# A change to a kernel

A Trainium2 kernel in Tile. Each change is traced through the code before it is run; then its result is given, and at the end why.

## The inputs

From the reference program:

~~~python
D_MODEL = 1024
BATCH = 1
SEQ = 512
DEPTH = 2
CTX_LEN = 256
GRID_W = 64
N_MIXERS = 4
MIX_GDN, MIX_RET, MIX_GLA, MIX_HYENA = 0, 1, 2, 3
CHUNK = 64
EPS = 1e-6
D_FF = -(-8 * D_MODEL // (3 * 256)) * 256
H_A = D_MODEL // 128
DK_A = 128
DV_A = 128
QK_A = H_A * DK_A
V_A = H_A * DV_A
GDN_QKV = 2 * QK_A + V_A
GDN_CONV = 5
GDN_IN = GDN_QKV + V_A + 4 * H_A
H_R = D_MODEL // 256
DK_R = 256
DV_R = 512
QK_R = H_R * DK_R
V_R = H_R * DV_R
RET_IN = 2 * QK_R + 2 * V_R
ROPE_BASE = 10000.0
H_C = 4
DK_C = D_MODEL // 2 // H_C
DV_C = D_MODEL // H_C
QK_C = H_C * DK_C
V_C = H_C * DV_C
GLA_RANK = 16
GLA_GATE_NORM = 16.0
GLA_IN = 2 * QK_C + 2 * V_C + 2 * GLA_RANK
HY_ORDER = 2
HY_CONV = 3
HY_EMB = 33
HY_FF = 64
HY_TARGET = 1e-2
HY_FAST = 0.3
HY_SLOW = 1.5
kernel_name = 'hybrid_interleaved_diffusion_trunk'
~~~

The reference program's inputs, by name, type and shape:

~~~text
x: float32 [1, 512, 1024]
c: float32 [1, 1024]
ctx: float32 [1, 256, 1024]
c_ctx: float32 [1024]
ada_w: float32 [2, 1024, 6144]
ada_b: float32 [2, 6144]
norm1_g: float32 [2, 1024]
norm2_g: float32 [2, 1024]
ffn_w1: float32 [2, 1024, 2816]
ffn_w3: float32 [2, 1024, 2816]
ffn_w2: float32 [2, 2816, 1024]
gdn_w_in: float32 [1, 1024, 4128]
gdn_conv_w: float32 [1, 5, 3072]
gdn_a_log: float32 [1, 2, 8]
gdn_dt_bias: float32 [1, 2, 8]
gdn_norm_g: float32 [1, 128]
gdn_w_out: float32 [1, 1024, 1024]
ret_w_in: float32 [1, 1024, 6144]
ret_norm_g: float32 [1, 4, 512]
ret_w_out: float32 [1, 2048, 1024]
gla_w_in: float32 [0, 1024, 3104]
gla_gate_w2: float32 [0, 2, 16, 512]
gla_gate_b: float32 [0, 2, 512]
gla_norm_g: float32 [0, 256]
gla_w_out: float32 [0, 1024, 1024]
hy_w_in: float32 [0, 1024, 3072]
hy_conv_w: float32 [0, 3, 3072]
hy_ff_w1: float32 [0, 33, 64]
hy_ff_b1: float32 [0, 64]
hy_ff_w2: float32 [0, 64, 64]
hy_ff_b2: float32 [0, 64]
hy_ff_w3: float32 [0, 64, 2048]
hy_sin_freq: float32 [0, 64]
hy_skip: float32 [0, 2, 1024]
hy_w_out: float32 [0, 1024, 1024]
final_norm_g: float32 [1024]
~~~

## The kernel

This version passes the check below. Parts that the changes do not touch are left out, as marked.

~~~python
from contextlib import ExitStack
from itertools import chain
import numpy as np
import concourse.bass as bass
import concourse.tile as tile
from concourse import mybir
from concourse._compat import with_exitstack
F32 = mybir.dt.float32
# ... lines 9 to 14 stand in the diff
PSUM = bass.MemoryType.PSUM
D = 1024
KT = D // 128
NL = 512
NC = 256
NT = NL + NC
FF = 2816
# ... lines 22 to 36 stand in the diff
SCAN = [3, 5, 2, 2, 3, 3, 1, 3, 1, 2, 4, 2, 1, 3, 2, 2, 3, 2]
MERGE = [0, 9, 0, 0, 2, 1, 0, 2, 0, 8, 0, 2, 0, 0, 6, 0, 0, 0, 10, 1, 2, 0, 1, 8, 0, 2, 2, 1, 0, 0, 1, 0, 10, 6]
GDN_BUFS = dict(U=2, kq=2, cb=2, kt=2, E=2, gm=2, vt=2, sg=2, R=2, vd=2, vn=2, S0=2, S1=2)
class Trunk:
    def __init__(self, ctx, tc, a):
# ... lines 42 to 57 stand in the diff
        self.psp = self.pool(es, "ps" + name, 1, space=PSUM)
        self.pst = tags
    def load_const(self, name, dtype=F32):
        nc = self.nc
        t = self.const.tile(list(self.a[name].shape), F32, name="k_" + name)
        nc.sync.dma_start(out=t, in_=self.a[name])
        return t
    def consts(self):
        nc = self.nc
# ... lines 67 to 71 left out
        self.x, self.acc = {}, {}
        self.hkey = None
        self.xces = ExitStack()
        self.gains = self.load_const("gains")
        self.adab = self.load_const("ada_b")
        self.mod = [self.const.tile([128, 48, 2], F32, name=f"mod{i}") for i in range(2)]
        self.cv = self.const.tile([128, KT, 2], F32, name="cv")
    def load_x(self, pool):
        for st, name in ((C, "ctxT"), (L, "xT")):
# ... lines 81 to 83 left out
    def ps(self, cols=512, kind="g"):
        return self.psp.tile([128, 512], F32, tag=kind, name="ps" + kind, bufs=self.pst[kind])[:, :cols]
    def hilo(self, src, hi, lo):
        nc = self.nc
        nc.scalar.activation(out=hi, in_=src, func=AF.Copy)
        nc.vector.tensor_tensor(out=lo, in0=src, in1=hi.bitcast(F32), op=ALU.subtract)
    def weights(self, src, tiles=None, k=1024):
        nc = self.nc
        raw = self.raw.tile([128, 1024], F32, tag="raw", name="raw")
        self.wq.dma_start(out=raw[:, :k], in_=src)
        if tiles is None:
            wp = self.wps[self.nw % len(self.wps)]
            self.nw += 1
            tiles = [wp.tile([128, 1024], F32R, tag="w" + c, name="w" + c) for c in "hl"]
        hi, lo = tiles
        self.hilo(raw[:, :k], hi[:, :k], lo[:, :k])
        return hi, lo
    def mm(self, *args, **kw):
        ins = self.nc.tensor.matmul(*args, **kw)
        if self.strict:
            self.tc.keep_in_program_order(ins)
    def tr(self, out, in_, ident):
# ... lines 106 to 124 stand in the diff
        cut = lambda t, k: t[:, k * 128:(k + 1) * 128]
        self.gemm(ps, [tuple(cut(t, k) for t in w) for k in range(KT)], [tuple(t[:, a:b] for t in hk) for hk in h[st]])
        return ps
    def rsqrt(self, s, n, tag="rsq"):
        nc = self.nc
        y = self.small.tile([128, 16], F32, tag=tag + "_y", name="rsq_y")[:, :n]
        b = self.small.tile([128, 16], F32, tag=tag + "_b", name="rsq_b")[:, :n]
        nc.vector.tensor_scalar(out=y.bitcast(I32), in0=s.bitcast(I32), scalar1=1, scalar2=None,
                                op0=ALU.logical_shift_right)
        nc.vector.tensor_scalar(out=y.bitcast(I32), in0=y.bitcast(I32), scalar1=-1.0,
                                scalar2=float(0x5F3759DF), op0=ALU.mult, op1=ALU.add)
        for _ in range(3):
            nc.vector.scalar_tensor_tensor(out=b, in0=y, scalar=-0.5, in1=y, op0=ALU.mult, op1=ALU.mult)
            nc.vector.tensor_tensor(out=b, in0=b, in1=s, op=ALU.mult)
            nc.vector.scalar_tensor_tensor(out=y, in0=b, scalar=1.5, in1=y, op0=ALU.add, op1=ALU.mult)
        return y
    def ada_start(self, pool):
        nc = self.nc
        c = self.small.tile([128, KT, 2], F32, tag="c", name="c")
# ... lines 144 to 148 left out
    def ada_load(self, blk, pool):
        raws = []
        for grp in range(2):
            raw = pool.tile([128, 4, 256], F32, tag="raw", name="raw")
            self.nc.sync.dma_start(out=raw, in_=self.a["ada_w"][blk, grp])
            raws.append(raw)
        return blk, raws
    def ada_flow(self, blocks):
        blocks = list(blocks)
        ahead = self.ada_load(blocks.pop(0), self.raw)
        while ahead:
            work, ahead = ahead, None
            for free in self.ada_steps(*work):
                if free and blocks:
                    ahead = self.ada_load(blocks.pop(0), self.raw)
                yield
    def ada_rows(self, pool, cols):
        nc = self.nc
# ... lines 167 to 187 stand in the diff
        for n in range(2):
            for q in range(4):
                self.mm(ps[32 * q:32 * q + 32, :], lhsT=self.cT[:, n * 4 + q, :], rhs=raws[n][:, q, :],
                        start=n == 0, stop=n == 1, tile_position=(0, 32 * q))
            yield n == 1
        if early:
            ev = early.tile([128, 512], F32, tag="t", name="adaev", bufs=2)[:, :256]
            nc.scalar.activation(out=ev, in_=ps, func=AF.Copy)
        else:
            ev = self.tmp.tile([128, 512], F32, tag="t", name="adaev")[:, :256]
            nc.vector.tensor_copy(out=ev, in_=ps)
        yield
        pt = self.ps(256, "x")
        for s in range(2):
            self.tr(pt[:, s * 128:(s + 1) * 128], ev[:, s * 128:(s + 1) * 128], self.ident)
        m = self.mod[0][:, blk * 2:blk * 2 + 2, :]
        nc.vector.tensor_reduce(
            out=m, in_=pt.rearrange("p (s g r) -> p s r g", s=2, g=8)[:, :, 0:2, :],
            axis=AX.X, op=ALU.add)
        b = self.adab[:, 0, blk * 2:blk * 2 + 2].unsqueeze(2).to_broadcast([128, 2, 2])
        nc.vector.tensor_tensor(out=m, in0=m, in1=b, op=ALU.add)
        yield
    def mod_scale(self, layer, which, a=0, b=KT):
        nc = self.nc
        if not a:
            self.hkey = (layer, which)
            self.h = {C: [], L: []}
            self.scale = self.const.tile([128, KT, 2], F32, name=f"A{layer}{which}")
        n = 1 if layer and which else 2
        sc = self.mod[layer][:, 24 * which + 8 + a:24 * which + 8 + b, :n]
        g = self.gains[:, 2 * layer + which, a:b].unsqueeze(2).to_broadcast([128, b - a, n])
# ... lines 219 to 231 stand in the diff
                eng = nc.gpsimd if st == C else nc.vector
                eng.tensor_scalar(out=t, in0=x, scalar1=sc, scalar2=sh, op0=ALU.mult, op1=ALU.add)
                eng.tensor_tensor(out=lo, in0=t, in1=hi.bitcast(F32), op=ALU.subtract)
        return self.h
    def rstd(self, unit, kind="x", early=None):
        nc = self.nc
        mm = nc.tensor.matmul
        st, lo, hi = unit
        n = hi - lo
        nb = n // 128
        ps = self.ps(2 * nb, "x")
        square = lambda out, k: nc.scalar.activation(out=out, in_=self.x[st][:, k, lo:hi], func=AF.Square)
        sums = lambda sq, b, **kw: mm(ps[:, 2 * b:2 * b + 2], lhsT=sq[:, b * 128:(b + 1) * 128],
                                      rhs=self.ones[:, 0:2], **kw)
        new = lambda name, tag="t": early.tile([128, 512], F32, tag=tag, name=name, bufs=2)[:, :n]
        if early:
            acc = new("sqacc", "a")
            square(acc, 0)
            for k in range(1, KT):
                sq = new("sq")
                square(sq, k)
                nc.vector.tensor_tensor(out=acc, in0=acc, in1=sq, op=ALU.add)
        else:
            acc = self.acc[st][:, lo:hi]
        for b in range(nb):
            sums(acc, b, start=True, stop=True)
        s = self.small.tile([128, 16], F32, tag="rms_s", name="rms_s")[:, :nb]
        nc.vector.tensor_scalar(out=s, in0=ps.rearrange("p (b t) -> p b t", t=2)[:, :, 0], scalar1=1.0 / D,
                                scalar2=EPS, op0=ALU.mult, op1=ALU.add)
        r = self.rsqrt(s, nb)
        rb = self.ps(n, kind)
        for b in range(nb):
            dg = self.small.tile([128, 128], F32, tag="diag", name="diag", bufs=2)
            nc.vector.tensor_scalar(out=dg, in0=self.ident, scalar1=r[:, b:b + 1], scalar2=None, op0=ALU.mult)
            mm(rb[:, b * 128:(b + 1) * 128], lhsT=self.ones, rhs=dg, start=True, stop=True)
        if early:
            for k in range(KT):
                xk = self.x[st][:, k, :]
                nc.vector.tensor_tensor(out=xk, in0=xk, in1=rb, op=ALU.mult)
        return rb
    def norm_mod(self, layer, which, units):
        nc = self.nc
        if self.hkey != (layer, which):
            self.mod_scale(layer, which)
        h, scale = self.h, self.scale
        for unit in units:
            st, a, b = unit
            rb = self.rstd(unit)
            s = 1 - st
            for k in range(KT):
                if len(h[st]) == k:
                    h[st].append(self.htile(st, k))
                t = self.tmp.tile([128, 512], F32, tag="t", name="ht")[:, :b - a]
                hi, lo = (v[:, a:b] for v in h[st][k])
                nc.vector.tensor_tensor(out=t, in0=self.x[st][:, k, a:b], in1=rb, op=ALU.mult)
                nc.scalar.activation(out=t, in_=t, func=AF.Identity, scale=scale[:, k, s:s + 1],
                                     bias=self.mod[layer][:, 24 * which + k, s:s + 1])
                self.hilo(t, hi, lo)
    def add_x(self, layer, which, unit, m, ps, src=None, dst=None, squares=False):
        st, a, b = unit
        x = self.x[st][:, m, a:b] if dst is None else dst
        self.nc.vector.scalar_tensor_tensor(
            out=x, in0=ps, scalar=self.mod[layer][:, 24 * which + 16 + m, 1 - st:2 - st],
            in1=x if src is None else src, op0=ALU.mult, op1=ALU.add)
        if squares:
            acc = self.acc[st][:, a:b]
            sq = acc if m == 0 else self.tmp.tile([128, 512], F32, tag="t", name="sq")[:, :b - a]
            self.nc.scalar.activation(out=sq, in_=x, func=AF.Square)
            if m:
                self.nc.vector.tensor_tensor(out=acc, in0=acc, in1=sq, op=ALU.add)
    def up(self, w1, w3, h, unit, g):
        nc = self.nc
        st, a, b = unit
        pa = self.proj(w1, h, unit)
        pb = self.proj(w3, h, unit)
        sl = self.tmp.tile([128, 512], F32, tag="t", name="silu")[:, :b - a]
        nc.scalar.activation(out=sl, in_=pa, func=AF.Silu)
        nc.vector.tensor_tensor(out=sl, in0=sl, in1=pb, op=ALU.mult)
        self.hilo(sl, *(t[:, a:b] for t in g))
    def ffn(self, layer, units, first, last, after):
        nc, tc = self.nc, self.tc
        with ExitStack() as es:
            self.psums(es, f"f{layer}", g=4, x=4)
            gp = self.pool(es, f"g{layer}")
            w2p = self.pool(es, f"w2{layer}")
            slot = lambda i: [w2p.tile([128, 1024], F32R, tag=f"w2{c}{i}", name="w2" + c) for c in "hl"]
            for q, (f0, f1) in enumerate(GROUPS):
                g = {(st, f): tuple(gp.tile([128, WIDTH[st]], F32R, tag=f"g{c}{st}{f % GSLOTS}", name="g" + c)
                                    for c in "hl") for f in range(f0, f1) for st, _, _ in units}
                w13 = lambda f: tuple(self.weights(self.a["w13"][layer, f, j],
                                                   slot(2 * (f - 1) + j) if q == 0 and f >= 1 else None)
                                      for j in range(2))
# ... lines 324 to 339 stand in the diff
                        for u in units:
                            self.up(*w, h, u, g[u[0], f])
                w2 = {f: self.weights(self.a["w2"][layer, f], slot(f - f0)) for f in range(f0, f1)}
                fs = range(f0, f1)
                ends = f1 == FT
                for i, u in enumerate(last if ends else units):
                    st, a, b = u
                    for m in range(KT):
                        if ends and i and m == P["lag"]:
                            after(last[0])
                        ps = self.ps(b - a)
                        cut = lambda t: t[:, m * 128:(m + 1) * 128]
# ... lines 352 to 363 stand in the diff
        rb = self.rstd(unit)
        for k in range(KT):
            t = self.x[L][:, k, a:b]
            nc.vector.scalar_tensor_tensor(out=t, in0=t, scalar=self.gains[:, 4, k:k + 1],
                                           in1=rb, op0=ALU.mult, op1=ALU.mult)
            nc.sync.dma_start(out=self.a["out"][:, k, a:b], in_=t)
    def gdn_consts(self, pool):
        nc = self.nc
        ut = pool.tile([128, 2, 128], F32, name="ut")
        nc.sync.dma_start(out=ut, in_=self.a["tri"][:, 2:4, :])
        self.ut = [ut[:, 0, :], ut[:, 1, :]]
        st = self.raw.tile([128, 1024], F32, tag="raw", name="raw").rearrange("p (a t) -> p a t", t=128)
        nc.sync.dma_start(out=st[:, 0:2, :], in_=self.a["tri"][:, 0:2, :])
        self.sl = []
        for d in range(2):
            t = pool.tile([128, 128], F32R, name=f"sl{d}")
            nc.scalar.activation(out=t, in_=st[:, d, :], func=AF.Copy)
            self.sl.append(t)
# ... lines 382 to 393 left out
    def gate_weights(self):
        raw = self.raw.tile([128, 1024], F32, tag="raw", name="raw")
        self.nc.sync.dma_start(out=raw[:, :256], in_=self.a["w_sc"])
        w = self.wps[0].tile([128, 1024], F32R, tag="wh", name="wsc")[:, :512]
        hi, lo = (w.rearrange("p (k g r) -> p k g r", g=2, r=32)[:, :, g, :] for g in range(2))
# ... lines 399 to 406 left out
    def gdn_gates(self, pool, h, w):
# ... lines 408 to 410 left out
        for st in (C, L):
# ... lines 412 to 414 left out
        sums = self.tmp.tile([128, 512], F32, tag="t", name="gsum")[:, :192]
# ... lines 416 to 428 left out
        tt, stt, ts = nc.vector.tensor_tensor, nc.vector.scalar_tensor_tensor, nc.vector.tensor_scalar
# ... lines 430 to 437 left out
        ts(out=u, in0=e, scalar1=1.0, scalar2=None, op0=ALU.add)
# ... lines 439 to 442 left out
        tt(out=lnf, in0=lnf, in1=u, op=ALU.mult)
        tt(out=gf, in0=gf, in1=lnf, op=ALU.subtract)
# ... lines 445 to 453 left out
        tt(out=fl(glo), in0=gf, in1=fl(ghi).bitcast(F32), op=ALU.subtract)
# ... lines 455 to 463 left out
        ts(out=fl(negc), in0=fl(egc), scalar1=-1.0, scalar2=None, op0=ALU.mult)
        nc.scalar.activation(out=fl(egl), in_=gc[:, 96:192], func=AF.Exp)
        tt(out=fl(bd), in0=gc[:, 96:192], in1=gc[:, 0:96], op=ALU.subtract)
        nc.scalar.activation(out=fl(bd), in_=fl(bd), func=AF.Exp)
        tt(out=fl(bd), in0=fl(bd), in1=fl(beta), op=ALU.mult)
        ts(out=fl(nb), in0=fl(beta), scalar1=-1.0, scalar2=None, op0=ALU.mult)
        self.gd = dict(beta=beta, g=g, ghi=ghi.bitcast(F32), glo=glo, egc=egc, negc=negc, egl=egl, bd=bd, nb=nb)
# ... lines 471 to 474 left out
        cut = lambda t, k: t[:, k * 128:(k + 1) * 128]
        for st in (C, L):
# ... lines 477 to 496 left out
    def conv(self, pb, t):
        nc, cw = self.nc, self.cw
        cb = self.new([128, 770], "cb")
        nc.scalar.activation(out=cb, in_=pb[:, 0:770], func=AF.Copy, scale=cw[:, t, 0:1])
        for j in range(1, 5):
            last = nc.vector.scalar_tensor_tensor(out=cb, in0=pb[:, j:j + 770], scalar=cw[:, t, j:j + 1], in1=cb,
                                                  op0=ALU.mult, op1=ALU.add)
        return cb, last.ins
# ... lines 505 to 511 left out
    def new(self, shape, tag, dt=F32):
        return self.wk.tile(shape, dt, tag=tag, name=tag, bufs=GDN_BUFS.get(tag, 1))
    def gdn_s1(self, z, h):
        nc = self.nc
        tt, ts = nc.vector.tensor_tensor, nc.vector.tensor_scalar
        act, tr = nc.scalar.activation, self.tr
        pg = lambda: self.ps(384, "x").rearrange("p (c t) -> p c t", t=128)
        new, hd = self.new, z["hd"]
        hooks = {n: [lambda: self.gates_b()] for n in P["gates"]} if hd == 0 else {}
        yield from self.lin(1, z, h, hooks, 0)
        kb, _ = self.conv(z["pb"], 8 + hd)
# ... lines 523 to 525 left out
            s = self.small.tile([128, 6], F32, tag="ks", name="ks")
# ... lines 527 to 577 left out
        qb, _ = self.conv(z["pb"], hd)
# ... lines 579 to 588 left out
        nc, gd, new, hd = self.nc, self.gd, self.new, z["hd"]
        mm = self.mm
# ... lines 591 to 608 left out
        nc, gd = self.nc, self.gd
        tt, stt, mm = nc.vector.tensor_tensor, nc.vector.scalar_tensor_tensor, self.mm
        px = lambda cols=512: self.ps(cols, "x")
        new, hd, kq, e = self.new, z["hd"], z["kq"], z["e"]
        col = lambda n, d, c: gd[n][:, d, c, hd:hd + 1]
# ... lines 614 to 631 left out
        nc, gd = self.nc, self.gd
        tt, stt = nc.vector.tensor_tensor, nc.vector.scalar_tensor_tensor
        act, mm = nc.scalar.activation, self.mm
        new, hd, kq, kt, vt, e, w = self.new, z["hd"], z["kq"], z["kt"], z["vt"], z["e"], self.w
        col = lambda n, d, c: gd[n][:, d, c, hd:hd + 1]
        oa = z["oa"] = new([128, 6, 128], "oa")
        s_ = {0: None, 1: None}
        order = ((0, 1, 2, 3, 4, 5), (1, 0, 5, 4, 3, 2))
# ... lines 640 to 694 left out
        new, oa, qe, sg = self.new, z["oa"], z["qe"], z["sg"]
# ... lines 696 to 705 left out
        for st in (C, L):
# ... lines 707 to 716 left out
        nc, new, hd, u = self.nc, self.new, z["hd"], z["u"]
# ... lines 718 to 736 left out
        blocks = t.rearrange("p (b k) -> p b k", b=2)[:, :, 0:128]
        return blocks.rearrange("p b (j i) -> p b j i", i=16)[:, :, :, 0:8]
    def gdn_inv16(self, z):
        nc, new, v, d2 = self.nc, self.new, z["v16"], self.dr2[z["hd"] % 2]
        tt, q1 = nc.vector.tensor_tensor, self.q1
# ... lines 742 to 744 left out
        vd, xd = self.diag8(v), self.diag8(x)
# ... lines 746 to 757 left out
        tt(out=t, in0=row(vf[:, 0:8, 8:16]), in1=colm(xf[:, 8:16, 8:16]), op=ALU.mult)
        reduce(b, t)
        tt(out=t, in0=row(xf[:, 0:8, 0:8]), in1=colm(b), op=ALU.mult)
# ... lines 761 to 767 left out
    def gdn_merge(self, z):
        nc, new, u, dx, w = self.nc, self.new, z["u"], z["dx"], self.w
        tt, act, mm = nc.vector.tensor_tensor, nc.scalar.activation, self.mm
# ... lines 771 to 829 left out
        lo, hi = slice(0, 64), slice(64, 128)
        ys = []
        for d in range(2):
            src, dst = (lo, hi) if d == 0 else (hi, lo)
            py = px(384).rearrange("p (c s) -> p c s", s=64)
            for c in range(6):
                mm(py[dst, c, :], lhsT=u[src, d, c, dst], rhs=wt[d][src, d, c, :], start=True, stop=True)
            ysb = new([128, 6, 64], f"ysb{d}")
            act(out=ysb[dst], in_=py[dst], func=AF.Copy)
            ys.append(ysb)
        yield M["y"]
        for d in range(2):
            src, dst = (lo, hi) if d == 0 else (hi, lo)
            pz = px(384).rearrange("p (c s) -> p c s", s=64)
            for c in range(6):
                mm(pz[src, c, :], lhsT=ys[d][dst, c, :], rhs=wf[d][dst, d, c, :], start=True, stop=True)
            act(out=w[src, d, :, dst], in_=pz[src], func=AF.Copy)
            for q in (lo, hi):
                act(out=w[q, d, :, q], in_=wf[d][q, d], func=AF.Copy)
    def gdn(self):
        nc, tc = self.nc, self.tc
# ... lines 851 to 859 stand in the diff
                wsc = self.gate_weights()
                aw = self.pool(x0s, "aw", P["aw"])
                for u in (UC, UL):
                    self.rstd(u, "g", early=x0)
                blocks = [self.ada_steps(*self.ada_load(b, aw), x0) for b in (0, 4, 1, 5, 2, 6, 3, 7)]
                self.order = [(0, 1), (0, 0), (1, 1), (0, 2), (1, 0), (0, 3), (1, 2), (1, 3)]
                self.order += [(i, j) for i in range(2, NH) for j in (1, 0, 2, 3)]
                self.wnext = self.weights(self.a["w_gdn"][self.order.pop(0)])
                self.pg = {u[0]: self.ps(u[2] - u[1], "x")[:64] for u in (UC, UL)}
                todo = []
                for n in range(9):
                    for steps in blocks[n:n + 1]:
                        for _ in range(3):
                            next(steps)
                    for steps in blocks[n - 1:n]:
                        for _ in steps:
                            pass
                    if n > 2 and n % 2 or n == 8:
                        ks = (n - 3, n - 2) if n % 2 else (6, 7)
# ... lines 879 to 897 left out
            ys = {st: [dp.tile([128, WIDTH[st]], F32, name=f"y{st}{k}") for k in range(KT)] for st in (C, L)}
            self.ylast = {}
            with ExitStack() as ws:
# ... lines 901 to 905 left out
                s1 = [self.gdn_s1(v, h) for v in z] + [tail, tail]
# ... lines 907 to 922 left out
                for i in range(NH):
# ... lines 924 to 928 left out
                    work = [[0, 0, self.gdn_out(z[i], ys)]]
                    if i + 1 < NH:
                        work.append([P["m"], 1, self.gdn_merge(z[i + 1])])
                    count = 0
                    pos = 0
                    while work:
                        w = min(work)
                        fill(i + 2, w[0] - pos)
                        pos = max(pos, w[0])
                        n = next(w[2], None)
                        if n is None:
                            work.remove(w)
                        elif w[1]:
                            w[0] = pos + MERGE[count]
                            count += 1
                        else:
                            w[0] = pos + n
                    if i == NH - 3:
                        fill(i + 2, 144 - taken[i + 2] - P["keep"])
# ... lines 948 to 954 stand in the diff
                out = self.gdn_out(z[NH - 1], ys)
                next(out)
                next(out, None)
                self.out_last(y)
                for m, u, ps in first:
# ... lines 960 to 974 stand in the diff
                        ps = ps[0]
                    else:
# ... lines 977 to 1016 stand in the diff
                ps = self.ps(u[2] - u[1])
# ... lines 1018 to 1024 stand in the diff
                            if count % P["ta"] == 0:
                                next(ada, None)
                            yield
            for u, ps in pss:
                self.add_x(0, 0, u, m, ps, src=self.part[u[0]][m], dst=self.part[u[0]][m])
        self.late = self.heads_out(ys, range(NH // 2, NH)), w
        for _ in ada:
            yield
    def rope(self, pool, ps, out):
        nc = self.nc
        tt = nc.vector.tensor_tensor
        t = [self.tmp.tile([128, 512], F32, tag="t", name="rope") for _ in range(2)]
        for i, (fa, fb, op) in enumerate(((0, 1, ALU.subtract), (1, 0, ALU.add))):
            tt(out=t[0], in0=ps[0], in1=self.cs[:, fa, :], op=ALU.mult)
            tt(out=t[1], in0=ps[1], in1=self.cs[:, fb, :], op=ALU.mult)
            nc.vector.tensor_tensor(out=t[0], in0=t[0], in1=t[1], op=op)
            self.hilo(t[0], *out[i])
            t = [self.tmp.tile([128, 512], F32, tag="t", name="rope") for _ in range(2)] if i == 0 else t
    def retention(self):
        nc, tc = self.nc, self.tc
        tt, stt, ts = nc.vector.tensor_tensor, nc.vector.scalar_tensor_tensor, nc.vector.tensor_scalar
        act, tr = nc.scalar.activation, nc.tensor.transpose
        with ExitStack() as es:
# ... lines 1048 to 1052 left out
            pair = lambda n, tag, bufs=1: tuple(
                rk.tile([128, n], F32R, tag=tag + p, name=tag + p, bufs=bufs) for p in "hl")
# ... lines 1055 to 1058 left out
            for hd in range(HR):
# ... lines 1060 to 1063 left out
                load = lambda j, n, *t: [self.weights(w[j + i], *(v[i] for v in t)) for i in range(n)]
# ... lines 1065 to 1109 left out
                for j in range(len(toks)):
                    ahead = scores(j + 1) if j < 5 else None
# ... lines 1112 to 1127 left out
                def gate(t):
                    sg = rk.tile([128, 512], F32, tag="sg", name="sg", bufs=2)
                    act(out=sg, in_=self.proj(self.weights(w[8 + t]), h, UL), func=AF.Silu)
                    return sg
                sgs = [gate(t) for t in range(2)]
                for t in range(4):
# ... lines 1134 to 1136 left out
                    yf = self.tmp.tile([128, 512], F32, tag="t", name="yf")
                    stt(out=yf, in0=ps, scalar=ng[:, hd, t:t + 1], in1=sgs[t], op0=ALU.mult, op1=ALU.mult)
                    ty = rk.tile([128, 1024], F32R, tag=f"y{t}", name="y")
                    y.append((ty[:, :512], ty[:, 512:]))
                    self.hilo(yf, *y[t])
                    if t < 2:
                        sgs.append(gate(t + 2))
                wo = [self.weights(w[12 + p]) for p in range(4)]
                for u in (UL,) if hd < HR - 1 else (UA, UB):
                    for m in range(KT):
                        if u == UB and m == P["lag"]:
                            self.norm_mod(1, 1, (UA,))
                        ps = self.ps(u[2] - u[1])
                        cut = lambda t, k: t[:, (m % 2) * 512 + k * 128:(m % 2) * 512 + (k + 1) * 128]
                        self.gemm(ps, [tuple(cut(t, k) for t in wo[m // 2]) for k in range(4)],
                                  [tuple(t[:, u[1]:u[2]] for t in yk) for yk in y])
                        self.add_x(1, 0, u, m, ps, squares=hd == HR - 1)
# ... lines 1154 to 1160 stand in the diff
def kernel_body(ctx: ExitStack, tc: tile.TileContext, a: dict):
    Trunk(ctx, tc, a).run()
def fm(a):
    return np.ascontiguousarray(a.T.reshape(KT, 128, -1).transpose(1, 0, 2))
def constants():
    f = np.float32
    o = {"ident": np.eye(128, dtype=f)}
    r = np.arange(128)
    t, j = r[:, None], r[None, :]
# ... lines 1170 to 1177 left out
    pos = np.arange(NL)
# ... lines 1179 to 1193 left out
def layouts(inp):
    o = constants()
    col = lambda g: np.asarray(g).reshape(-1, KT, 128).transpose(2, 0, 1)
# ... lines 1197 to 1220 left out
    wo = inp["ret_w_out"][0].reshape(HR, 4, 128, 4, 2, 128).transpose(0, 3, 2, 4, 1, 5).reshape(HR, 4, 128, 1024)
# ... lines 1222 to 1239 left out
~~~

## The check

Each version is built for the chip and then run in the instruction-level simulator with its race detector on. The run must end, and the outputs must be finite and agree with the reference within bounds. A version can fail by a data race, a semaphore race, a deadlock, NaN or inf, wrong values, a read of memory that it has not written, or a refusal by the build. The simulator fills memory that was never written with NaN and refuses most reads of bytes that still belong to an earlier tile. Tile gives a tile its slot at its first write; tiles of one tag take their slots in the order in which the code first writes them, while other ready work may be reordered; a deadlock over slots is found when the kernel is built. The race detector takes semaphore waits and drains, with what follows from them, as order. Queue order serves between TensorE's matmuls and transposes, except in the row-tile case below; on another engine it does not order a compute instruction's write after an earlier compute instruction's read, whatever the distance. It also counts as data races, when nothing orders them, two engines on one PSUM bank and 32-partition quadrant, reads included; two matmuls from different row tiles of one tiling mode into one bank and quadrant; and two Pool instructions in which different Q7 cores both read or both write the same 16 partitions, the cores being counted from each operand's start partition. A wait on an engine's compute instruction covers its earlier compute instructions. Most reads of SBUF or PSUM bytes last written under another tensor's name are refused, padding included.

## Change 1, to the kernel above

~~~diff
--- before.py
+++ after.py
@@ -9,6 +9,7 @@
 F32R = mybir.dt.float32r
 I32 = mybir.dt.int32
 U8 = mybir.dt.uint8
+BF16 = mybir.dt.bfloat16
 AF = mybir.ActivationFunctionType
 ALU = mybir.AluOpType
 AX = mybir.AxisListType
@@ -22,15 +23,24 @@
 FT = FF // 128
 EPS = 1e-6
 C, L = 0, 1
+J = 2
+HALF = NT // 2
 WIDTH = {C: NC, L: NL}
 UC, UL, UA, UB = (C, 0, NC), (L, 0, NL), (L, 0, NL // 2), (L, NL // 2, NL)
-OFF = {C: 0, L: NC}
+U1, U2 = (J, 0, HALF), (J, HALF, NT)
+OFF = {C: 0, L: NC, J: 0}
+PIECES = {U1: ((C, 0, NC), (L, NC, HALF)), U2: ((L, HALF, NT),)}
+PAIRS = FT // 2
+EARLY = 2
+DOWN = ((0, 6), (6, 12), (12, 17), (17, 22))
+ADA = [(0, c) for c in range(42, 48)] + [(1, c) for c in range(48)]
+ADA = ADA[:26], ADA[26:]
 NH = 8
 HR = 4
 GROUPS = ((0, 3), (3, 7), (7, 11), (11, 14), (14, 18), (18, 22))
 GSLOTS = 6
 PEB = 21
-TICK = 4
+TICK = 11
 H = dict(ktr=20, qsq=32, dec=14, ds=3, gram=31, vtr=44, invh=40)
 M = dict(a=10, y=5, z=12, z3=11, per=6, py=1)
 P = dict(ta=3, gates=(4, 5, 19), d0=20, nl=2, nr=1, lag=2, g0=30, aw=12, pro=((0, 72), (1, 36), (0, 36), (1, 36), (0, 12), (-1, 0), (0, 24), (1, 17)), out=49, m=1, e6=6, ahead=2, keep=30)
@@ -42,16 +52,18 @@
         self.ctx, self.tc, self.nc, self.a = ctx, tc, tc.nc, a
         pool = lambda name, bufs, **kw: self.pool(ctx, name, bufs, **kw)
         self.const = pool("const", 1)
+        self.dp = ctx.enter_context(tc.tile_pool(name="dp", bufs=1, space=bass.MemoryType.DRAM))
         self.tmp = pool("tmp", 4)
         self.small = pool("small", 4)
-        self.hp = pool("hp", 1)
-        self.raw = pool("raw", 3)
-        self.wps = [pool("wp", 3)]
-        self.nw = 0
         self.wq = self.nc.sync
         self.strict = False
-        self.side, self.ticks, self.done = None, 0, 0
+        self.side, self.ticks = None, 0
         self.consts()
+    def work(self, es):
+        self.hp = self.pool(es, "hp")
+        self.raw = self.pool(es, "raw", 3)
+        self.wps = [self.pool(es, "wp", 3)]
+        self.nw = 0
     def pool(self, es, name, bufs=1, **kw):
         return es.enter_context(self.tc.tile_pool(name=name, bufs=bufs, reuse_waits="tile", **kw))
     def psums(self, es, name, **tags):
@@ -106,19 +118,20 @@
         ins = self.nc.tensor.transpose(out, in_, ident)
         if self.strict:
             self.tc.keep_in_program_order(ins)
-    def mm3(self, ps, w, r, first, last):
+    def mm3(self, ps, w, r, first, last, **kw):
         mm = self.mm
-        mm(ps, lhsT=w[0], rhs=r[0], start=first, stop=False)
-        mm(ps, lhsT=w[0], rhs=r[1], start=False, stop=False)
-        mm(ps, lhsT=w[1], rhs=r[0], start=False, stop=last)
+        mm(ps, lhsT=w[0], rhs=r[0], start=first, stop=False, **kw)
+        mm(ps, lhsT=w[0], rhs=r[1], start=False, stop=False, **kw)
+        mm(ps, lhsT=w[1], rhs=r[0], start=False, stop=last, **kw)
+    def tick(self):
+        self.ticks += 1
+        if self.side and self.ticks % TICK == 0:
+            next(self.side, None)
     def gemm(self, ps, ws, rs):
         n = len(ws)
         for k in range(n):
             self.mm3(ps, ws[k], rs[k], k == 0, k == n - 1)
-            if self.side and rs[k][0].shape[-1] == NL:
-                self.ticks += 1
-                if self.ticks % TICK == 0:
-                    next(self.side, None)
+            self.tick()
     def proj(self, w, h, unit):
         st, a, b = unit
         ps = self.ps(b - a)
@@ -167,21 +180,15 @@
         cb = pool.tile([128, 2, D], F32, name="crow")
         nc.sync.dma_start(out=cb, in_=self.a["cR"].unsqueeze(0).to_broadcast([128, 2, D]))
         nc.scalar.activation(out=cb, in_=cb, func=AF.Silu)
-        self.done = 0
         for layer, col in cols:
             raw = pool.tile([128, D], F32, tag="raw", name="raw")
             nc.sync.dma_start(out=raw, in_=self.a["ada_t"][48 * layer + col - 2 * PEB])
             for v in range(1 if layer == 0 or col < 16 else 0, -1, -1):
-                part = self.adab[:, layer, col:col + 1]
-                for i in range(2):
-                    q = slice(512 * i, 512 * i + 512)
-                    out = self.tmp.tile([128, 512], F32, tag="t", name="prod") if v else raw[:, q]
-                    acc = self.mod[layer][:, col, v:v + 1] if i else self.small.tile([128, 1], F32, tag="dot", name="dot")
-                    nc.vector.tensor_tensor_reduce(out=out, in0=raw[:, q], in1=cb[:, v, q], scale=1.0, scalar=part,
-                                                   op0=ALU.mult, op1=ALU.add, accum_out=acc)
-                    part = acc
-                    yield
-            self.done += 1
+                out = self.tmp.tile([128, 512], F32, tag="t", name="prod").bitcast(BF16) if v else raw
+                nc.vector.tensor_tensor_reduce(out=out, in0=raw, in1=cb[:, v, :], scale=1.0,
+                                               scalar=self.adab[:, layer, col:col + 1], op0=ALU.mult, op1=ALU.add,
+                                               accum_out=self.mod[layer][:, col, v:v + 1])
+                yield
     def ada_steps(self, blk, raws, early=None):
         nc = self.nc
         ps = self.ps(256, "x")
@@ -219,13 +226,22 @@
         nc.vector.scalar_tensor_tensor(out=self.scale[:, a:b, :n], in0=sc, scalar=1.0, in1=g, op0=ALU.add, op1=ALU.mult)
     def htile(self, st, k):
         return tuple(self.hp.tile([128, WIDTH[st]], F32R, tag=f"h{c}{st}{k}", name="h" + c) for c in "hl")
+    def jtile(self, k, name="h"):
+        return tuple(self.hp.tile([128, NT], F32R, tag=f"h{c}{k}", name=name + c) for c in "hl")
+    @staticmethod
+    def cut(pair, unit):
+        st, a, b = unit
+        return tuple(t[:, OFF[st] + a:OFF[st] + b] for t in pair)
     def norm_early(self, ks):
         nc = self.nc
         self.mod_scale(0, 0, ks[0], ks[-1] + 1)
+        for k in ks:
+            pair = self.jtile(k)
+            for u in (UC, UL):
+                self.h[u[0]].append(self.cut(pair, u))
         for st, a, b in (UC, UL):
             for k in ks:
-                hi, lo = pair = self.htile(st, k)
-                self.h[st].append(pair)
+                hi, lo = self.h[st][k]
                 t = self.tmp.tile([128, 512], F32, tag="t", name="ht")[:, :b]
                 x, sc, sh = self.x[st][:, k, :], self.scale[:, k, 1 - st:2 - st], self.mod[0][:, k, 1 - st:2 - st]
                 nc.scalar.activation(out=hi, in_=x, func=AF.Identity, scale=sc, bias=sh)
@@ -324,16 +340,11 @@
                 if q == 0:
                     ws = [w13(f) for f in range(f0, f1)]
                     h = self.h
-                    if not layer:
-                        cols = [(0, c) for c in range(2 * PEB, 48)] + [(1, c) for c in range(48)]
-                        self.side = self.ada_rows(self.pool(es, "ar", 1), cols)
                     for i, u in enumerate(first):
                         for f in range(f0, f1):
                             if not i and f == P["nl"]:
                                 self.norm_mod(layer, 1, first[1:])
                             self.up(*ws[f], h, u, g[u[0], f])
-                    while self.side and self.done < 48 - 2 * PEB:
-                        next(self.side)
                 else:
                     for f in range(f0, f1):
                         w = w13(f)
@@ -352,12 +363,201 @@
                         self.gemm(ps, [tuple(cut(t) for t in w2[f]) for f in fs],
                                   [tuple(t[:, a:b] for t in g[st, f]) for f in fs])
                         self.add_x(layer, 1, u, m, ps, squares=ends)
-                    if ends and not i:
-                        for _ in self.side or ():
-                            pass
-                        self.side = None
-            if layer:
-                after(last[1])
+            after(last[1])
+    def norm_half(self, unit, blocks):
+        nc = self.nc
+        _, a, b = unit
+        rb = self.rstd(unit)
+        for k in range(KT):
+            x = self.xj[:, k, a:b]
+            nc.vector.tensor_tensor(out=x, in0=x, in1=rb, op=ALU.mult)
+            for st, lo, hi in PIECES[unit]:
+                v = self.xj[:, k, lo:hi]
+                nc.scalar.activation(out=v, in_=v, func=AF.Identity, scale=self.scale[:, k, 1 - st:2 - st],
+                                     bias=self.mod[0][:, 24 + k, 1 - st:2 - st])
+        part = lambda half, up, q: self.xj[:, 4 * up + 2 * q:4 * up + 2 * q + 2, HALF * half:HALF * half + HALF]
+        def keep(name, q, src):
+            hi, lo = (t[:, 2 * q:2 * q + 2, :] for t in blocks[name])
+            self.hilo(src, hi, lo)
+        if unit == U1:
+            for name, up in (("11", 0), ("21", 1)):
+                for q in range(2):
+                    keep(name, q, part(0, up, q))
+            return
+        new = lambda name: self.tt.tile([128, 2, HALF], F32, tag=name, name=name, bufs=2)
+        tt = lambda o, x, y: nc.vector.tensor_tensor(out=o, in0=x, in1=y, op=ALU.subtract)
+        t = []
+        for q in range(2):
+            t1, t2 = new("t1"), new("t2")
+            tt(t1, part(1, 0, q), part(0, 0, q))
+            tt(t2, part(1, 1, q), t1)
+            keep("t2", q, t2)
+            t.append((t1, t2))
+        for q in range(2):
+            t3 = new("t3")
+            tt(t3, part(1, 1, q), part(1, 0, q))
+            keep("t3", q, t3)
+        for q in range(2):
+            keep("t1", q, t[q][0])
+        for q in range(2):
+            t4 = new("t3")
+            tt(t4, part(0, 1, q), t[q][1])
+            keep("t4", q, t4)
+        for q in range(2):
+            keep("22", q, part(1, 1, q))
+    def up_pairs(self, es):
+        nc = self.nc
+        tt = nc.vector.tensor_tensor
+        add, sub = ALU.add, ALU.subtract
+        late = self.pool(es, "late")
+        rp = self.pool(es, "r8", 4)
+        bp = self.pool(es, "blk")
+        wr = self.pool(es, "wr", 5)
+        up = self.pool(es, "upk")
+        blk = lambda p, n: tuple(p.tile([128, 4, HALF], F32R, tag=n + c, name="b" + n + c) for c in "hl")
+        blocks = {n: blk(late, n) for n in ("t2", "t3", "t1", "t4", "22")}
+        blocks |= {n: blk(bp, n) for n in ("11", "21")}
+        self.mod_scale(0, 1)
+        raws = {}
+        def load(f):
+            raws[f] = rp.tile([128, 2, 1024], F32, tag="r", name="raw")
+            nc.sync.dma_start(out=raws[f], in_=self.a["w13"][0, f].rearrange("j p c -> p j c"))
+        def conv(src):
+            w = tuple(wr.tile([128, 2, 512], F32R, tag="w" + c, name="w" + c) for c in "hl")
+            self.hilo(src, *w)
+            return w
+        def product(ps, w, name, more=False):
+            bh, bl = blocks[name]
+            for j in range(2):
+                o = ps[:, j, 0:HALF]
+                for k in range(4):
+                    self.mm3(o, tuple(t[:, j, k * 128:(k + 1) * 128] for t in w), (bh[:, k, :], bl[:, k, :]),
+                             k == 0 and not more, k == 3, skip_group_check=True)
+                    self.tick()
+        bank = lambda: self.psp.tile([128, 2, 512], F32, tag="g", name="psg", bufs=3)
+        two = lambda ps: ps[:, :, 0:HALF]
+        new = lambda tag, n=1: up.tile([128, 2, HALF], F32, tag=tag, name=tag, bufs=n)
+        def gate(sa, sb, f, unit):
+            s = self.tmp.tile([128, 512], F32, tag="t", name="silu")[:, :HALF]
+            nc.scalar.activation(out=s, in_=sa, func=AF.Silu)
+            g = up.tile([128, HALF], F32, tag="go", name="go", bufs=3)
+            tt(out=g, in0=s, in1=sb, op=ALU.mult)
+            nc.sync.dma_start(out=self.gd[f][:, unit[1]:unit[2]], in_=g)
+        def first(i):
+            a = bank()
+            product(a, conv(raws[2 * i][:, :, 0:512]), "11")
+            p1 = new("p1", 2)
+            nc.scalar.activation(out=p1, in_=two(a), func=AF.Copy)
+            return a, p1
+        def second(i, a):
+            product(a, conv(raws[2 * i][:, :, 512:1024]), "21", True)
+            gate(a[:, 0, 0:HALF], a[:, 1, 0:HALF], 2 * i, U1)
+        def sums(i):
+            r, q = raws[2 * i], raws[2 * i + 1]
+            sp = lambda: up.tile([128, 2, 512], F32, tag="s", name="s", bufs=3)
+            s1, s2, s3 = sp(), sp(), sp()
+            pt = nc.gpsimd.tensor_tensor
+            pt(out=s1, in0=q[:, :, 0:512], in1=q[:, :, 512:1024], op=add)
+            pt(out=s2, in0=s1, in1=r[:, :, 0:512], op=sub)
+            pt(out=s3, in0=r[:, :, 0:512], in1=q[:, :, 0:512], op=sub)
+            return s1, s2, s3
+        def rest(i, a, p1, mid=None):
+            r, q = raws[2 * i], raws[2 * i + 1]
+            s1, s2, s3 = sums(i)
+            b = bank()
+            product(b, conv(s2), "t2")
+            u2 = new("u2")
+            tt(out=u2, in0=two(b), in1=p1, op=add)
+            if mid:
+                mid()
+            product(b, conv(s3), "t3", True)
+            u3 = new("u3")
+            tt(out=u3, in0=two(b), in1=p1, op=add)
+            s4 = up.tile([128, 2, 512], F32, tag="s", name="s", bufs=3)
+            nc.gpsimd.tensor_tensor(out=s4, in0=r[:, :, 512:1024], in1=s2, op=sub)
+            c = bank()
+            product(c, conv(s1), "t1")
+            tt(out=u3, in0=two(c), in1=u3, op=add)
+            gate(u3[:, 0, :], u3[:, 1, :], 2 * i + 1, U2)
+            product(b, conv(q[:, :, 512:1024]), "t4", True)
+            tt(out=p1, in0=two(b), in1=p1, op=add)
+            gate(p1[:, 0, :], p1[:, 1, :], 2 * i + 1, U1)
+            product(c, conv(s4), "22", True)
+            tt(out=u2, in0=two(c), in1=u2, op=add)
+            gate(u2[:, 0, :], u2[:, 1, :], 2 * i, U2)
+        for i in range(EARLY):
+            load(2 * i)
+        self.norm_half(U1, blocks)
+        begun = [first(i) for i in range(EARLY)]
+        with ExitStack() as ts:
+            self.tt = self.pool(ts, "tt")
+            self.norm_half(U2, blocks)
+        self.xjes.close()
+        for i in range(EARLY):
+            second(i, begun[i][0])
+        ar = self.pool(es, "ar", 1)
+        self.side = self.ada_rows(ar, ADA[0])
+        for i in range(PAIRS):
+            if i < EARLY:
+                load(2 * i + 1)
+                rest(i, *begun[i])
+            else:
+                load(2 * i)
+                load(2 * i + 1)
+                a, p1 = first(i)
+                rest(i, a, p1, lambda: second(i, a))
+    def down_groups(self, es):
+        nc = self.nc
+        gp = self.pool(es, "gd")
+        w2p = self.pool(es, "w2d")
+        self.raw = self.pool(es, "rawd", 3)
+        x = {L: self.pool(self.ctx, "xl", side="right"), C: self.pool(self.xces, "xc", side="right")}
+        for st in (C, L):
+            self.x[st] = x[st].tile([128, KT, WIDTH[st]], F32, name=f"x{st}")
+            self.acc[st] = x[st].tile([128, WIDTH[st]], F32, name=f"acc{st}")
+        self.side = self.ada_rows(self.pool(es, "ar2"), ADA[1])
+        slot = lambda f: [w2p.tile([128, 1024], F32R, tag="w2" + c, name="w2" + c, bufs=9) for c in "hl"]
+        for n, (f0, f1) in enumerate(DOWN):
+            fs = range(f0, f1)
+            g, w2 = {}, {}
+            for f in fs:
+                t = gp.tile([128, NT], F32, tag="gr", name="graw", bufs=2)
+                nc.sync.dma_start(out=t, in_=self.gd[f])
+                g[f] = tuple(gp.tile([128, NT], F32R, tag="g" + c, name="g" + c, bufs=9) for c in "hl")
+                self.hilo(t, *g[f])
+                w2[f] = self.weights(self.a["w2"][0, f], slot(f))
+                if n == 0 and f == f0:
+                    for k in range(KT):
+                        for st in (C, L):
+                            nc.sync.dma_start(out=self.x[st][:, k, :],
+                                              in_=self.xd[k][:, OFF[st]:OFF[st] + WIDTH[st]])
+            ends = f1 == FT
+            order = [(u, m) for u in (U1, U2) for m in range(KT)] if ends else \
+                    [(u, m) for m in range(KT) for u in (U1, U2)]
+            for u, m in order:
+                ps = self.ps(HALF)
+                self.gemm(ps, [tuple(t[:, m * 128:(m + 1) * 128] for t in w2[f]) for f in fs],
+                          [tuple(t[:, u[1]:u[2]] for t in g[f]) for f in fs])
+                for st, lo, hi in PIECES[u]:
+                    v = (st, lo - OFF[st], hi - OFF[st])
+                    self.add_x(0, 1, v, m, ps[:, lo - u[1]:hi - u[1]], squares=ends)
+    def side_rest(self):
+        for _ in self.side:
+            pass
+        self.side = None
+    def ffn0(self):
+        self.gd = [self.dp.tile([128, NT], F32, name=f"gd{f}") for f in range(FT)]
+        with ExitStack() as es:
+            self.psums(es, "f0", g=3, x=2)
+            self.up_pairs(es)
+            self.side_rest()
+        with ExitStack() as ps:
+            self.psums(ps, "d0", g=6, x=2)
+            with ExitStack() as es:
+                self.down_groups(es)
+                self.side_rest()
+            self.work(self.ctx)
+            self.norm_mod(1, 0, (UC,))
     def final(self, unit):
         nc = self.nc
         st, a, b = unit
@@ -851,9 +1051,10 @@
         with ExitStack() as es:
             pool = lambda name, bufs, **kw: self.pool(es, name, bufs, **kw)
             self.psums(es, "g", g=2, x=6)
+            self.work(es)
             gk = pool("gk", 1)
             self.ada_start(gk)
-            dp = es.enter_context(tc.tile_pool(name="dp", bufs=1, space=bass.MemoryType.DRAM))
+            dp = self.dp
             with ExitStack() as x0s:
                 x0 = self.pool(x0s, "x0")
                 self.load_x({C: x0, L: x0})
@@ -948,7 +1149,7 @@
                     else:
                         fill(i + 2, P["e6"] if i == NH - 2 else 1000)
                 y, wo = self.late
-                first = [(m, u, self.ps(u[2] - u[1], "x")) for m in range(P["ahead"]) for u in (UC, UL)]
+                first = [(m, u, self.ps(u[2] - u[1], "x")) for m in range(P["ahead"]) for u in (U1, U2)]
                 for m, u, ps in first:
                     for k in range(3):
                         self.out_k(ps, wo[m], y, u, k, 0)
@@ -960,15 +1161,15 @@
                     self.out_k(ps, wo[m], y, u, 3, 0)
                 self.strict = False
                 self.wq = nc.sync
-            x = {L: self.pool(self.ctx, "xl", side="right"), C: self.pool(self.xces, "xc", side="right")}
-            for st in (C, L):
-                self.x[st] = x[st].tile([128, KT, WIDTH[st]], F32, name=f"x{st}")
-                self.acc[st] = x[st].tile([128, WIDTH[st]], F32, name=f"acc{st}")
-            wop = self.pool(es, "wo")
+            self.xjes = ExitStack()
+            xj = self.pool(self.xjes, "xj", side="right")
+            self.xj = xj.tile([128, KT, NT], F32, name="xj")
+            self.acc[J] = xj.tile([128, NT], F32, name="accj")
+            self.xd = [self.dp.tile([128, NT], F32, name=f"xd{k}") for k in range(KT)]
+            wop = self.pool(es, "wo", side="right")
             for m in range(P["ahead"], KT):
-                wo.append(self.gout(m, 1, None if m == P["ahead"] else
-                                    [wop.tile([128, 512], F32R, tag=f"o{c}{m}", name="wo") for c in "hl"]))
-            for u in (UC, UL):
+                wo.append(self.gout(m, 1, [wop.tile([128, 512], F32R, tag=f"o{c}{m}", name="wo") for c in "hl"]))
+            for u in (U1, U2):
                 for m in range(KT):
                     ps = [q for n, v, q in first if (n, v) == (m, u)]
                     if ps:
@@ -977,40 +1178,51 @@
                         ps = self.ps(u[2] - u[1])
                         for k in range(4):
                             self.out_k(ps, wo[m], y, u, k, 0)
-                    self.add_x(0, 0, u, m, ps, src=self.part[u[0]][m], squares=True)
-                    if u == UL and m == P["lag"]:
-                        self.norm_mod(0, 1, (UC,))
+                    self.add_j(u, m, ps)
+    def add_j(self, unit, m, ps):
+        nc = self.nc
+        _, a, b = unit
+        x, src = self.xj[:, m], self.part[J][m]
+        for st, lo, hi in PIECES[unit]:
+            nc.vector.scalar_tensor_tensor(out=x[:, lo:hi], in0=ps[:, lo - a:hi - a],
+                                           scalar=self.mod[0][:, 16 + m, 1 - st:2 - st], in1=src[:, lo:hi],
+                                           op0=ALU.mult, op1=ALU.add)
+        acc = self.acc[J][:, a:b]
+        sq = acc if m == 0 else self.tmp.tile([128, 512], F32, tag="t", name="sq")[:, :b - a]
+        nc.scalar.activation(out=sq, in_=x[:, a:b], func=AF.Square)
+        if m:
+            nc.vector.tensor_tensor(out=acc, in0=acc, in1=sq, op=ALU.add)
+        nc.sync.dma_start(out=self.xd[m][:, a:b], in_=x[:, a:b])
     def gout(self, m, half, tiles=None):
         return self.weights(self.a["w_gout"][m, :, 512 * half:512 * half + 512], tiles, 512)
     def out_k(self, ps, w, y, unit, k, first):
-        self.mm3(ps, tuple(t[:, k * 128:(k + 1) * 128] for t in w), y[unit[0]][k], k == first, k == 3)
+        self.mm3(ps, tuple(t[:, k * 128:(k + 1) * 128] for t in w), self.cut(y[k], unit), k == first, k == 3)
     def heads_out(self, ys, heads):
-        y = {C: [], L: []}
+        y = []
         for i, k in enumerate(heads):
-            raw = None
-            for st in (C, L):
-                pair = tuple(self.hp.tile([128, WIDTH[st]], F32R, tag=f"h{c}{st}{i}", name="y" + c) for c in "hl")
-                y[st].append(pair)
-                if k < NH - 1:
-                    if raw is None:
-                        raw = self.raw.tile([128, 1024], F32, tag="raw", name="raw")
-                    t = raw[:, OFF[st]:OFF[st] + WIDTH[st]]
-                    self.nc.gpsimd.dma_start(out=t, in_=ys[st][k])
-                    self.hilo(t, *pair)
+            y.append(self.jtile(i, "y"))
+            if k < NH - 1:
+                raw = self.raw.tile([128, 1024], F32, tag="raw", name="raw")
+                for u in (UC, UL):
+                    t = raw[:, OFF[u[0]]:OFF[u[0]] + WIDTH[u[0]]]
+                    self.nc.gpsimd.dma_start(out=t, in_=ys[u[0]][k])
+                    self.hilo(t, *self.cut(y[i], u))
         return y
     def out_last(self, y):
-        for st in (C, L):
-            self.hilo(self.ylast[st], *y[st][3])
+        for u in (UC, UL):
+            self.hilo(self.ylast[u[0]], *self.cut(y[3], u))
     def gdn_tail(self, ys):
         y = self.heads_out(ys, range(NH // 2))
-        self.part = {st: [] for st in (C, L)}
+        self.part = {st: [] for st in (C, L, J)}
         w = self.gout(0, 0)
         ada, count = self.ada_flow(range(8, PEB)), 0
         for m in range(KT):
+            t = self.hp.tile([128, NT], F32R, tag=f"h{'hl'[m // 4]}{4 + m % 4}", name="xp").bitcast(F32)
+            self.part[J].append(t)
             for st, name in ((C, "ctxT"), (L, "xT")):
-                t = self.hp.tile([128, WIDTH[st]], F32R, tag=f"h{'hl'[m // 4]}{st}{4 + m % 4}", name="xp").bitcast(F32)
-                self.nc.sync.dma_start(out=t, in_=self.a[name][:, m, :])
-                self.part[st].append(t)
+                v = t[:, OFF[st]:OFF[st] + WIDTH[st]]
+                self.nc.sync.dma_start(out=v, in_=self.a[name][:, m, :])
+                self.part[st].append(v)
             wm, w = w, self.gout(m + 1, 0) if m + 1 < KT else [self.gout(j, 1) for j in range(P["ahead"])]
             pss = []
             for u in (UC, UL):
@@ -1018,7 +1230,7 @@
                 pss.append((u, ps))
                 for k in range(4):
                     for j, (a, b) in enumerate(((0, 0), (0, 1), (1, 0))):
-                        self.mm(ps, lhsT=wm[a][:, k * 128:(k + 1) * 128], rhs=y[u[0]][k][b], start=k + j == 0,
+                        self.mm(ps, lhsT=wm[a][:, k * 128:(k + 1) * 128], rhs=self.cut(y[k], u)[b], start=k + j == 0,
                                 stop=k == 3 and j == 2)
                         if u == UL or (3 * k + j) % 2:
                             count += 1
@@ -1154,7 +1366,7 @@
             self.wps.pop()
     def run(self):
         self.gdn()
-        self.ffn(0, (UC, UL), (UC, UL), (UC, UL), lambda u: self.norm_mod(1, 0, (u,)))
+        self.ffn0()
         self.retention()
         self.ffn(1, (UL,), (UA, UB), (UA, UB), self.final)
 @with_exitstack
~~~

### Trace

1. Hunks in order.
 - Constants: `BF16`, joint stream `J` with `HALF` = 384, `PIECES`, `PAIRS` = 11, `ADA` split 26/28, `TICK` = 11.
 - `__init__`/`work`: `hp`, `raw`, `wps` become scoped pools; a DRAM pool `dp` stays open.
 - `mm3`/`tick`/`gemm`: keywords pass through; every k step ticks.
 - `ada_rows`: one 1024-wide reduce per column and `v`, with the v=1 scratch viewed as bf16.
 - `jtile`, `cut`, `norm_early`: 768-wide `h` tiles, cut per stream.
 - `ffn`: side work leaves; `after(last[1])` becomes unconditional.
 - New `norm_half`, `up_pairs`, `down_groups`, `ffn0`.
 - `gdn`, `add_j`, `out_k`, `heads_out`, `out_last`, `gdn_tail`: output in units U1, U2 into `xj`, copied to DRAM `xd`.

2. Is the seven-product algebra right? Let r, q be the even and odd f weights, and let 0:512 and 512:1024 be contraction halves. A11 = r low, A12 = r high, A21 = q low, A22 = q high. `part(half, up, q)` gives B11, B21, B12, B22. The code forms s1 = A21+A22, s2 = s1−A11, s3 = A11−A21, s4 = A12−s2; t1 = B12−B11, t2 = B22−t1, t3 = B22−B12, t4 = B21−t2.
 In `rest`, u2 = s2·t2+p1. Bank b then gains s3·t3, so u3 = b+p1, and c = s1·t1 makes u3 = C22, stored for odd f, U2. Adding q-high·t4 to b gives C21 for odd f, U1; adding s4·B22 to c gives C12 for even f, U2. `second` adds A12·B21 to p1's bank: C11. All four match.

3. Does accumulation survive the reads in between? `product` has `k == 0 and not more` as start, per bank j, with output `ps[:, j, 0:HALF]`: 1536 of 2048 bytes. The Trainium skill's PSUM page says Vector and Scalar accesses leave the written bits alone, so a later start=False adds. No other group starts in those banks while the tile lives.

4. PSUM slots: `bank()` is two banks with bufs=3, six in all; x=2 makes eight. Early trips hold a0, a1; `rest(0)` takes b0 in the third slot. c0 follows `second(0)`, whose gate is a0's last read. From i=2 on, a, b and c are the three live tiles, and `mid` finishes a before c starts. No circular wait. In `d0`, g=6 and x=2 also make eight.

5. SBUF slots. `s` has three: s4 needs one while s1 and s2 are still read, but s3 is freed by `conv(s3)`, written earlier. The next s3 needs s4's end, `conv(s4)`, earlier too. `r` has four: loads 0, 2, 1, 3, then 4, 5 after `rest(0)` and `rest(1)`. `p1` holds two and the third follows. In `tt`, t1 and t2 keep both slots; t4 reuses t3's after `keep("t3", ...)`. These close.

6. Operand legality: `tt(out=u3, in0=two(c), in1=u3)` has one PSUM input, and each instruction of the gates has at most one. The `gpsimd` sums touch SBUF only, from partition 0. `norm_half` multiplies SBUF by `rb` in PSUM. DMAs touch SBUF and DRAM only.

7. `ada_rows`: a [128,512] fp32 tile viewed as bf16 is [128,1024], matching `raw`. The kept result, `accum_out`, is fp32 in `mod`. When v=0 the product overwrites `raw`, after v=1 has read it. Whether a builder check objects to the narrow discarded output is not shown.

8. Are modulation columns ready? `ADA[0]` has (0,42..47) and (1,0..19): 12+32+4 = 48 yields. The 77 products make 616 ticks, 56 turns; `side_rest` drains any left before `down_groups` reads columns 40..47. `mod_scale(0, 1)` and its biases need 24..39, filled by blocks 8..20. The second part, 28 yields, is drained before `norm_mod(1, 0, (UC,))`, which needs columns below 16.

9. Missing writes? `xj` is filled per piece for all m by `add_j`; `accj` starts at m=0 by writing `acc` itself. `xd` receives both units from x before `norm_half` scales x in place, and Tile orders that overwrite after the DMA read. `down_groups` loads x from `xd` before `add_x`. `acc` for L gets 0:128 under U1 and 128:512 under U2, each from m=0 in the final group. `gd[f]` gets both halves for f even and odd. All bytes are written before reading.

10. `hp` tags: y uses h0..3 in both parts, xp takes h4..7 in both, eight tiles for eight m. Heads 4..7 retake 0..3 after the first y is consumed. `cut` adds OFF 0, 256, 0, so C and L views abut. `work(self.ctx)` rebuilds `hp` before `norm_mod` needs it; `rawd` serves `weights` meanwhile.

11. Space in `up_pairs`, bytes per partition: late 10×6144 = 61440; r8 32768; blk 24576; wr 40960; upk 6144+3072+3072+4608+12288 = 29184. That is 188928. With `ar` 12288 and `tmp` 8192 it is 209408 of about 212,800, leaving about 3,400 for constants and small tiles, whose full list is left out. While `tt` (18432) and `xj` (27648) are open, a sum that reserves every slot of every open pool gives 235008 before `tmp`: too much. Counting slots by their lifetime removes r8's second pair (16384) and s, u2, u3, go (23040), none yet written: 195584, plus `tmp` 203776, which fits. The Tile description has overlapping-lifetime tensors made disjoint and slots taken at first write, which favours the second count, but pool reservation is not printed.

12. `down_groups`: gd 6144+55296, w2d 73728, rawd 12288, x 27648, ar2 12288, tmp 8192: 195584, some 17 KB clear.

13. Weighing: algebra, accumulation, slots and first writes close. The riskiest new access is the continued accumulation into a bank already read; it is closed by `k == 0 and not more` together with `skip_group_check=True`. The open risk is a space refusal around `self.tt`, then the bf16 output. The forecast is a pass, with a refusal as the main alternative.

Verdict before the run: it passes the check (chance of passing: 63 in 100).

### Result

The version was refused by the build.

~~~text
ValueError: Not enough space for pool "upk" with 28.5 kb per partition, max_allocated=0 in MemoryType.SB. There was 9.71875 kb per partition left
  Pool allocated at kernel.py:68
  line 1448, in kernel: kernel_body(tc, aps)
~~~

## Trying a fix

The message asks 28.5 kb for `upk` and has 9.71875 kb left, so pools reserve every slot when opened; step 11's second count fails. Before it stand `late` 60, `r8` 32, `blk` 24, `wr` 40 and, on the right, `xj` 27. The line `up = self.pool(es, "upk")` reserves s, u2, u3 and go (22.5) before `self.xjes.close()`, though only `p1` (6) is written earlier. Moving it is not enough: 9.72 minus 6 cannot hold `tt` (18), and later 9.72 plus 27 minus 28.5 leaves 8.22 for `ar` (12). A repair must supply 14.28 before the close and 3.78 after. Three `wr` slots give 16 at both places; each pair is consumed by the product it feeds. Splitting `r8` would help only before the close.

~~~diff
--- before.py
+++ after.py
@@ -413,6 +413,6 @@
         rp = self.pool(es, "r8", 4)
         bp = self.pool(es, "blk")
-        wr = self.pool(es, "wr", 5)
-        up = self.pool(es, "upk")
+        wr = self.pool(es, "wr", 3)
+        pp = self.pool(es, "p1k")
         blk = lambda p, n: tuple(p.tile([128, 4, HALF], F32R, tag=n + c, name="b" + n + c) for c in "hl")
         blocks = {n: blk(late, n) for n in ("t2", "t3", "t1", "t4", "22")}
@@ -447,5 +447,5 @@
             a = bank()
             product(a, conv(raws[2 * i][:, :, 0:512]), "11")
-            p1 = new("p1", 2)
+            p1 = pp.tile([128, 2, HALF], F32, tag="p1", name="p1", bufs=2)
             nc.scalar.activation(out=p1, in_=two(a), func=AF.Copy)
             return a, p1
@@ -494,4 +494,5 @@
             self.norm_half(U2, blocks)
         self.xjes.close()
+        up = self.pool(es, "upk")
         for i in range(EARLY):
             second(i, begun[i][0])
~~~

From the printed 9.71875 kb, three `wr` slots give 25.72; `p1k` leaves 19.72 and `tt` 1.72. After both closes, `upk` at 22.5 leaves 24.22 and `ar` 12.22. The closures use `up` only after it is assigned. Fewer `wr` slots add no circular wait, since each product directly follows its conversion. Remaining risks are the bf16 output in `ada_rows` and faults hidden in `down_groups`, whose sum of about 198.3 kb seems to fit. Chance of passing: 77 in 100.

The patched version passed the check.

The run confirms that the build now places these pools and that `down_groups` fits; the patched version was not run on a chip. The patch cures the fault for the check. It gives up two `wr` slots, so fewer converted pairs can be held ahead of their products. Since all edits ran together, neither the slot cut nor the pool move is proven alone, and the totals of 1.72 and 12.22 kb left stay computed.

## Why change 1 failed

The rule that decides the case is the one that the message bears out: a pool needs room for all its slots beside every other pool open at that point, whichever scope opened it, even with nothing written in it. Binding a slot at its first write does not put that off.

Before the change there was no `up_pairs`. The pools of `ffn` that it replaced had fitted beside the open `x` pools, since that version passed the build.

On a chip. The build refuses this version, so no program exists and nothing reaches a chip.

The trace in hindsight. Step 11 did reach the place: "a sum that reserves every slot of every open pool gives 235008 before `tmp`: too much". It then set that sum aside for a count by lifetime, 203776, on the ground that slots are "taken at first write". That assumed, unchecked, that a slot's binding time also sets the pool's reservation. The code opens `tt` in a `with ExitStack() as ts` and keeps a separate `xjes` to release `xj`, which shows space being managed by pool scope. Step 13 also put the risk of a refusal around `self.tt`, but the refusal came earlier, at `upk`: with full slots, the step's 188928, `xj` and `tmp` come to 224768 there, above about 212,800 before `tt` opens.

The later total was also too easy. Its spare bytes, about 3,400, are already filled by `mod`, `diag`, `rsq_y`, `rsq_b`, `rms_s` and 128-wide `ident` and `ones`, before `adab` and the rest. Step 12's 17 KB leaves out the same tiles. Taking a limit of about 212,800, the pools open at the refusal and the space it reports leave about 7,300 bytes for constants and small tiles, so 9952 bytes are clear there, which is still room.

Step 8 counts 77 products, but `self.side` is set after four of them: 73 products, 584 ticks, about 53 turns. The 48 yields still finish.

The bf16 scratch of step 7 stands unchanged in the patched version, which passed, so it was no fault for this check.

To carry over. When a change opens or enlarges a pool, add every open pool at its full slots at each point where a pool opens, with the pools that close later still counted; a slot bound at its first write does not delay the pool's reservation.
